# A change to a kernel

A Trainium2 kernel in raw Bass. Each change is traced through the code before it is run; then its result is given, and at the end why.

## The inputs

From the reference program:

~~~python
D_MODEL = 1024
BATCH = 1
SEQ = 512
DEPTH = 2
DEC_BATCH = 1
DEC_SEQ = 32
PAST_LEN = 256
CHUNK = 64
Q_BLOCK = 128
H_A = 4
D_A = D_MODEL // 16
DV_A = 2 * D_A
ATT_WIDTH = H_A * DV_A
H_M = 4
D_M = D_MODEL // 16
ML_WIDTH = H_M * D_M
CONV_CH = D_MODEL // 4
CONV_K = 3
MIX_WIDTH = ATT_WIDTH + ML_WIDTH + CONV_CH
H_X = 4
D_X = D_MODEL // H_X
N_MEM = 256
D_FF = -(-8 * D_MODEL // (3 * 256)) * 256
NUM_BUCKETS = 32
MAX_DISTANCE = 128
EPS = 1e-6
IN_WIDTHS = (H_A * 2 * D_A, H_A * 2 * D_A, H_A * DV_A, ML_WIDTH, ML_WIDTH, ML_WIDTH, ML_WIDTH, H_M, H_M, CONV_CH, CONV_CH, CONV_CH)
IN_COLS = sum(IN_WIDTHS)
kernel_name = 'hybrid_streaming_encoder_step'
~~~

The reference program's inputs, by name, type and shape:

~~~text
x_prompt: float32 [1, 512, 1024]
x_sample: float32 [1, 32, 1024]
mem_prompt: float32 [1, 256, 1024]
cache_att_k: float32 [2, 1, 256, 4, 128]
cache_att_v: float32 [2, 1, 256, 4, 128]
cache_mem_k: float32 [2, 1, 256, 4, 256]
cache_mem_v: float32 [2, 1, 256, 4, 256]
state_mlstm_C: float32 [2, 1, 4, 64, 64]
state_mlstm_n: float32 [2, 1, 4, 64]
state_mlstm_m: float32 [2, 1, 4]
state_conv: float32 [2, 1, 2, 256]
norm_mix: float32 [2, 1024]
w_in: float32 [2, 1024, 3336]
mlstm_gate_bias: float32 [2, 2, 4]
conv_w: float32 [2, 3, 256]
lambda_params: float32 [2, 4, 64]
norm_att_heads: float32 [2, 512]
norm_mlstm_heads: float32 [2, 256]
w_out: float32 [2, 1024, 1024]
norm_cross: float32 [2, 1024]
w_cq: float32 [2, 1024, 1024]
w_ck: float32 [2, 1024, 1024]
w_cv: float32 [2, 1024, 1024]
w_co: float32 [2, 1024, 1024]
norm_ffn: float32 [2, 1024]
w_gate: float32 [2, 1024, 2816]
w_up: float32 [2, 1024, 2816]
w_down: float32 [2, 2816, 1024]
rel_bias: float32 [32, 4]
norm_final: float32 [1024]
~~~

## The kernel

This version passes the check below. Parts that the changes do not touch are left out, as marked.

~~~python
import math
from contextlib import ExitStack
import concourse.bass as bass
import numpy as np
from concourse import mybir
F32 = mybir.dt.float32
F32R = mybir.dt.float32r
I32 = mybir.dt.int32
ALU = mybir.AluOpType
ACT = mybir.ActivationFunctionType
AX = mybir.AxisListType
P = 128
D = 1024
KT = D // P
SEQ, DEC, PAST, N_MEM = 512, 32, 256, 256
DEPTH = 2
T = SEQ + DEC
HALF = T // 2
HALVES = ((0, HALF), (HALF, T))
H_A, D_A, DV_A = 4, 64, 128
H_M, D_M, L_M = 4, 64, 64
NC_M = SEQ // L_M + 1
TM = NC_M * L_M
HC = H_M * NC_M
H_X, D_X = 4, 256
D_FF = 2816
FT = D_FF // P
FFH = FT // 2
EPS = 1e-6
MASKED = -1e30
BIAS_SCALE = 8.0
NQ = SEQ // P
OFF = {}
# ... lines 34 to 38 left out
ML_FILL = [("qa", 1), ("ka", 1)]
ATT_FILL = [("va", 1), ("ck", 0), ("qa", 2), ("ka", 2), ("va", 2), ("qa", 3), ("ka", 3), ("va", 3),
            ("ck", 1), ("cv", 0), ("ck", 2), ("ck", 3), ("cv", 1)]
TAIL_FILL = [("ck", 4), ("ck", 5)]
CROSS_FILL = [[("cq", 2), ("cq", 3), ("cv", 2)], [("cq", 4), ("cq", 5), ("ck", 6), ("ck", 7)],
              [("cq", 6), ("cq", 7), ("cv", 3)]]
FINISHED = (4, 5, 0, 1, 2, 3)
KORD = (0, 1, 4, 5, 6, 7, 2, 3)
C_ID, C_ANTI, C_BLK, C_MASK, C_SEL, C_CHUNK, C_HOT = 0, 128, 256, 384, 448, 704, 713
C_ALL = C_HOT + 640
RAW, LA = 3, 1
NHL = LA + 1
# ... lines 51 to 72 left out
    units, tiles, steps = [], [], []
# ... lines 74 to 85 left out
        for n, (w, r0, nk, c0, k0) in enumerate(parts):
# ... lines 87 to 104 left out
        for n, (before, behind) in enumerate(phases):
# ... lines 106 to 170 left out
    def residual(kind, m0=0):
        for m in range(m0, KT):
            steps.extend(tile(kind, m))
            if m and kind != "down0":
                steps.append(("stat", (kind, m - 1)))
        if kind != "down0":
            steps.append(("stat", (kind, KT - 1)))
# ... lines 178 to 216 left out
def banks_of(kind, j):
    banks = {"params": (0,), "norm_sum": (2,), "norm": (2, 3), "rows_last": (1,), "rows_carry": (2,), "rows_turn": (0,),
             "ml_score": (0, 1, 2, 3), "ml_turn": (0, 1, 2, 3), "ml_state": (0, 2), "ml_out": (1, 3), "a_turn": (0, 1, 2, 3), "a_score": (0, 1), "a_prob": (2,), "a_mix": (3,),
             "mk_turn": (3,), "f_sum": (2,), "f_scale": (2, 3), "x_keys": (3,), "x_prob": (2,), "x_mix": (2, 3)}
    if kind == "x_score":
        return (job(j) % 2,)
    return banks.get(kind, ())
def job(j):
    return (NQ + 1) * j[0] + j[1]
class Plan:
    def __init__(self):
        self.units, self.tiles, self.steps, self.early = build_units()
# ... lines 229 to 240 left out
PLAN = Plan()
SUMS = [step for step in PLAN.steps if step[0] in ("norm_sum", "f_sum")]
INS = ["x_prompt", "x_sample", "mem_prompt", "cache_att_k", "cache_att_v", "cache_mem_k", "cache_mem_v",
# ... lines 244 to 246 left out
OUTS = [("y_prompt", (1, SEQ, D)), ("y_sample", (1, DEC, D)),
# ... lines 248 to 254 left out
EVEN_ODD = ((0, D_M), (D_M, P))
def ml_blocks(b):
    return [(b, c) for c in range(NC_M - 1)] if b < 2 else [(0, NC_M - 1), (1, NC_M - 1)]
def att_shape(i):
    return (P, P * i, P * (i + 1)) if i < NQ else (DEC, SEQ, PAST + DEC)
def hybrid_streaming_encoder_step(nc, dram, out):
    ctx = ExitStack()
    with ctx:
        ctx.enter_context(nc.allow_non_contiguous_dma(reason="a few short rows of parameters and states"))
        def sb(name, shape, dt=F32):
            return ctx.enter_context(nc.sbuf_tensor(name, shape, dt))
        def sem(name):
            return ctx.enter_context(nc.semaphore(name))
# ... lines 268 to 270 left out
        raw = sb("raw", [P, RAW, KT, P])
# ... lines 272 to 275 left out
        bias8 = sb("bias8", [P, H_A, SEQ])
        const = sb("const", [P, C_HOT])
# ... lines 278 to 312 left out
        def region(name, shape, dt=F32, at=None):
            words = int(np.prod(shape[1:]))
            if at is None:
                at = top[0]
                top[0] += (words + 7) // 8 * 8
            assert at + words <= size, (name, at + words, size)
            return nc.alloc_sbuf_tensor_at(name, shape, dt, offset=base + 4 * at)
        FW = FFH * T
# ... lines 321 to 384 left out
        hot = region("hot", [32, 640])
        rb = region("rb", [32, H_A])
        trow = region("trow", [H_A, 640])
        y_st = region("y_st", [P, NQ + 1, D], at=0)
        y_tmp = region("y_tmp", [P, 2, T], at=(NQ + 1) * D)
        g_next, g_cross, g_ffn = par[:, 0:8], par[:, 8:16], par[:, 16:24]
        g_att, g_ml, w_conv = par[:, 24:28], par[:, 28:30], par[:, 30:36]
        def bank(name):
            return ctx.enter_context(nc.psum_tensor(name, [P, 512], F32))
        proj = [[bank(f"proj{s}{h}") for h in range(2)] for s in range(2)]
        wk = [bank(f"work{b}") for b in range(4)]
        raw_in = [sem(f"raw_in{r}") for r in range(RAW)]
        split_hi, split_lo = sem("split_hi"), sem("split_lo")
        unit_done = sem("unit_done")
        slot_free = [sem(f"slot_free{s}") for s in range(2)]
        full = [sem(f"full{b}") for b in range(4)]
        free = [sem(f"free{b}") for b in range(4)]
        params_in, bias_in, rows_spread = sem("params_in"), sem("bias_in"), sem("rows_spread")
        root_ready = sem("root_ready")
# ... lines 404 to 423 left out
        sems = [*raw_in, split_hi, split_lo, unit_done, *slot_free, *full, *free, params_in, bias_in, rows_spread, root_ready, xn_hi_s, xn_lo_s, xg_hi_s, xg_lo_s, sq_ready, sq_added, head_sq, pads_set,
                o_sig, biased, ls_in, ls_out, scan_done, carry_done, gate_in, gate_exp, diag_done, conv_done, lam_sums,
                lam_exp, lam_done, ml_exp, ml_dec, ml_h, *past_in, a_neg, a_exp, a_ready, *xmem_in, x_negd, x_exp, x_ready,
                xo_hi_s, hid_in, g_act_s, hid_hi_s, hid_lo_s, k_stored, mk_stored, mv_stored, *v_stored, stored, own_dve,
                own_act]
        units, tiles, steps = PLAN.units, PLAN.tiles, PLAN.steps
        def mixers_stored(e):
            e.wait_ge(stored, 16 * 10)
            e.wait_ge(k_stored, 32 * H_A)
            for r in range(2):
                e.wait_ge(v_stored[r], 32 * (H_A // 2))
        def head_tile(k):
            return att_o[:, k, :] if k < H_A else mq[:, k - H_A, 0:T] if k < 6 else oc[:, k - 6, :]
        def next_operand(name):
            return {"out": (g_cross, xg_hi, xg_lo), "co": (g_ffn, xg_hi, xg_lo), "down1": (g_next, xn_hi, xn_lo)}[name]
        def stat_at(j):
            return KT * ("out", "co", "down1").index(j[0]) + j[1]
        def to_split(n, a, b):
            pair = units[n]["kind"] in ("out", "co")
            if pair and units[n]["j"] == 0 and b == KT:
                return [n + LA + 1]
            return [n + LA] if a == 0 and not (pair and units[n]["j"] == 1) else []
        def memory_stored(e):
            e.wait_ge(mk_stored, 16 * H_X)
            e.wait_ge(mv_stored, 16)
        def wide(w):
            return w.rearrange("p k c -> p (k c)").rearrange("p (k c) -> p k c", c=2 * P)
        def token_sums(pe, bank, x, columns):
            n = columns.shape[-1]
            for t in range(NQ):
                nc.tensor.matmul(bank[:, n * t:n * t + n], x[:, P * t:P * t + P], columns, start=True, stop=True)
            return nc.tensor.matmul(bank[0:DEC, n * NQ:n * NQ + n], x[:, SEQ:T], columns, start=True, stop=True)
        def inverse_root(v, settle, n):
            x, w, r = ms[:, 0:n], ms_work[:, 0:n], root[:, 0:n]
            settle(v.tensor_scalar(w.bitcast(I32), x.bitcast(I32), 1, None, ALU.logical_shift_right))
            settle(v.tensor_scalar(r.bitcast(I32), w.bitcast(I32), -1, 0x5F3759DF, ALU.mult, ALU.add))
            for step in range(3):
                settle(v.tensor_tensor(w, x, r, ALU.mult))
                settle(v.scalar_tensor_tensor(out=w, in0=w, scalar=-0.5, in1=r, op0=ALU.mult, op1=ALU.mult))
                last = v.scalar_tensor_tensor(out=r, in0=w, scalar=1.5, in1=r, op0=ALU.add, op1=ALU.mult)
                if step < 2:
                    settle(last)
            return last
        def tile_full(e, kind, j):
            e.wait_ge(unit_done, PLAN.tile_of[kind, j][1] + 1)
        def tile_read(e, kind, j):
            n = PLAN.tile_of[kind, j][0]
            e.wait_ge(slot_free[n % 2], PLAN.slot_freed[n])
        def bank_full(e, kind, j, b):
            e.wait_ge(full[b], PLAN.fills[kind, j, b])
        def bank_read(e, kind, j, b):
            e.wait_ge(free[b], PLAN.fills[kind, j, b])
        def banks_free(e, kind, j, banks=None):
            for b in banks_of(kind, j) if banks is None else banks:
                if PLAN.filled_before[kind, j][b]:
                    e.wait_ge(free[b], PLAN.filled_before[kind, j][b])
        names = ("p_id", "p_small", "p_tab", "p_m", "p_row", "p_hk", "p_set", "p_gt", "p_gc", "p_xs", "p_xsc", "p_xt", "p_xc",
                 "p_sq", "p_add", "p_xh", "p_tr", "p_tc", "p_mt", "p_mh", "p_ml", "p_bm", "p_bc")
        (p_id, p_small, p_tab, p_m, p_row, p_hk, p_set, p_gt, p_gc, p_xs, p_xsc, p_xt, p_xc,
         p_sq, p_add, p_xh, p_tr, p_tc, p_mt, p_mh, p_ml, p_bm, p_bc) = (sem(n) for n in names)
        p_x = [sem(f"p_x{h}") for h in range(2)]
        mem_bank = (proj[0][1], proj[1][1], wk[1], wk[3])
        bias_bank = (wk[0], wk[2], proj[0][0], proj[1][0])
        with nc.Block() as block:
            @block.sync
            def _(sp):
                x = dram["x_prompt"].rearrange("o (t p) d -> p (o t) d", p=P)
                sp.dma_start(const[:, 0:P], dram["consts"][:, 0:P]).then_inc(p_id, 16)
                sp.dma_start(g_in[:], dram["norm_mix"][0].rearrange("(k p) -> k p", p=P)).then_inc(p_small, 16)
                sp.dma_start(x_in[0:DEC, NQ, :], dram["x_sample"][0]).then_inc(p_small, 16)
                for h in range(2):
                    c = slice(D // 2 * h, D // 2 * (h + 1))
                    sp.dma_start(x_in[:, 0:NQ, c], x[:, :, c]).then_inc(p_x[h], 16)
                sp.dma_start(hot[:], dram["consts"][0:32, C_HOT:C_ALL]).then_inc(p_tab, 16)
                sp.dma_start(rb[:], dram["rel_bias"]).then_inc(p_tab, 16)
                sp.dma_start(const[:, P:C_HOT], dram["consts"][:, P:C_HOT]).then_inc(p_tab, 16)
                sp.dma_start(m_in[:], dram["mem_prompt"].rearrange("o (t p) d -> p (o t) d", p=P)).then_inc(p_m, 16)
                sp.wait_ge(p_tc, 2)
                sp.dma_start(dram["by_distance"], trow[:]).then_inc(p_row, 16)
                sp.wait_ge(p_row, 16)
                shifted = bass.AP(tensor=dram["by_distance"].tensor, offset=0, ap=[[1, P], [640, H_A], [1, SEQ]])
                sp.dma_start(hankel[:], shifted).then_inc(p_hk, 16)
            @block.tensor
            def _(pe):
                tp = nc.tensor.transpose
                pe.wait_ge(p_id, 16)
                pe.wait_ge(p_small, 32)
                tp(wk[2][:, 0:KT], g_in[:], ident[0:KT, 0:KT]).then_inc(p_gt, 1)
                for k in range(KT):
                    last = tp(wk[0][:, DEC * k:DEC * k + DEC], x_in[0:DEC, NQ, P * k:P * k + P], ident[0:DEC, 0:DEC])
                last.then_inc(p_xs, 1)
                for k in range(KT):
                    if k % (KT // 2) == 0:
                        pe.wait_ge(p_x[k // (KT // 2)], 16)
                    if k >= 2:
                        pe.wait_ge(p_xc, k - 1)
                    for t in range(NQ):
                        last = tp(proj[k % 2][0][:, P * t:P * t + P], x_in[:, t, P * k:P * k + P], ident)
                    last.then_inc(p_xt, 1)
                    if k == 3:
                        pe.wait_ge(p_tab, 48)
                        nc.tensor.matmul(wk[1][0:H_A, 0:512], rb[:], hot[:, 0:512], start=True, stop=True).then_inc(p_tr, 1)
                        nc.tensor.matmul(wk[3][0:H_A, 0:P], rb[:], hot[:, 512:640], start=True, stop=True).then_inc(p_tr, 1)
                pe.wait_ge(p_m, 16)
                pe.wait_ge(p_tc, 2)
                for n in range(KT // 2):
                    for k in (0, 1):
                        for t in range(2):
                            last = tp(mem_bank[n][:, N_MEM * k + P * t:N_MEM * k + P * t + P],
                                      m_in[:, t, P * (2 * n + k):P * (2 * n + k) + P], ident)
                    last.then_inc(p_mt, 1)
                pe.wait_ge(p_hk, 16)
                pe.wait_ge(p_xc, KT)
                for h in range(H_A):
                    nc.tensor.matmul(bias_bank[h][:], const[:, C_ANTI:C_ANTI + P], hankel[:, h, :], start=True, stop=True).then_inc(p_bm, 1)
            @block.scalar
            def _(act):
                af = nc.scalar.activation
                act.wait_ge(p_xsc, 1)
                act.wait_ge(p_gc, 1)
                for k in range(KT):
                    act.wait_ge(p_xt, k + 1)
                    af(xT[:, k, 0:SEQ], proj[k % 2][0][:], ACT.Copy).then_inc(p_xc, 1)
                    act.wait_ge(p_xc, k + 1)
                    if k >= 3:
                        act.wait_ge(p_add, k - 2)
                    af(sq[:, k % 2, :] if k else ssum[:], xT[:, k, :], ACT.Square).then_inc(p_sq, 1)
                    af(xn_hi[:, k, :], xT[:, k, :], ACT.Copy, scale=g_first[:, k:k + 1]).then_inc(p_xh, 1)
                for n in range(KT // 2):
                    act.wait_ge(p_mt, n + 1)
                    af(mem_hi[:, 2 * n:2 * n + 2, :], mem_bank[n][:].rearrange("p (k t) -> p k t", k=2), ACT.Copy).then_inc(p_mh, 1)
                for h in range(H_A):
                    act.wait_ge(p_bm, h + 1)
                    af(bias8[:, h, :], bias_bank[h][:], ACT.Copy, scale=BIAS_SCALE).then_inc(p_bc, 1)
            @block.gpsimd
            def _(pool):
                nc.gpsimd.memset(w_hi[:, 0].bitcast(F32), 0.0)
                nc.gpsimd.memset(w_lo[:, 0].bitcast(F32), 0.0)
                nc.gpsimd.memset(ones[:], 1.0).then_inc(p_set, 1)
            @block.vector
            def _(dve):
                v = nc.vector
                v.memset(ms[:], 1.0)
                v.memset(one_t[:], 1.0)
                dve.wait_ge(p_gt, 1)
                v.tensor_copy(g_first[:], wk[2][:, 0:KT]).then_inc(p_gc, 1)
                dve.wait_ge(p_xs, 1)
                v.tensor_copy(xT[:, :, SEQ:T], wk[0][:, 0:KT * DEC].rearrange("p (k t) -> p k t", k=KT)).then_inc(p_xsc, 1)
                dve.wait_ge(p_gc, 1)
                for k in range(KT):
                    if k == 4:
                        dve.wait_ge(p_tr, 1)
                        v.tensor_copy(trow[:, 0:512], wk[1][0:H_A, 0:512]).then_inc(p_tc, 1)
                        dve.wait_ge(p_tr, 2)
                        v.tensor_copy(trow[:, 512:640], wk[3][0:H_A, 0:P]).then_inc(p_tc, 1)
                    dve.wait_ge(p_xh, k + 1)
                    v.scalar_tensor_tensor(out=xn_lo[:, k, :], in0=xT[:, k, :], scalar=g_first[:, k:k + 1],
                                           in1=xn_hi[:, k, :].bitcast(F32), op0=ALU.mult, op1=ALU.subtract)
                    if k:
                        dve.wait_ge(p_sq, k + 1)
                        if k >= 2:
                            dve.wait_ge(p_add, k - 1)
                        v.tensor_tensor(ssum[:], ssum[:], sq[:, k % 2, :], ALU.add).then_inc(p_add, 1)
                for n in range(KT // 2):
                    dve.wait_ge(p_mh, n + 1)
                    v.tensor_tensor(mem_lo[:, 2 * n:2 * n + 2, :], mem_bank[n][:].rearrange("p (k t) -> p k t", k=2),
                                    mem_hi[:, 2 * n:2 * n + 2, :].bitcast(F32), ALU.subtract).then_inc(p_ml, 1)
                dve.wait_ge(p_bc, H_A)
                v.memset(bias8[0:64, :, SEQ - 64:SEQ], MASKED)
        nc.all_engine_barrier()
        with nc.Fori(0, DEPTH) as L:
            with nc.Block() as block:
                @block.sync
                def _(sp):
                    def load(dst, src, s):
                        sp.dma_start(dst, src).then_inc(s, 16)
                    def weights(n):
                        if n < len(units):
                            u, r = units[n], n % RAW
                            if n >= RAW:
                                sp.wait_ge(split_lo, n - RAW + 1)
                            w = of(u["w"]).rearrange("l (k p) n -> p (l k) n", p=P)
                            dst = wide(raw[:, r]) if u["m"] > P else raw[:, r, 0:u["nk"], 0:u["m"]]
                            load(dst, w[:, u["r0"]:u["r0"] + u["nk"], u["c0"]:u["c0"] + u["m"]], raw_in[r])
                    def of(name):
                        return dram[name][bass.ds(L, 1)]
                    def to(name):
                        return out[name][bass.ds(L, 1)]
                    def load_past(h):
                        r = h % 2
                        load(past_k[:, r], of("cache_att_k").rearrange("l b (t p) h d -> p (l b t) h d", p=P)[:, :, h, :], past_in[r])
                        load(past_v[:, r], of("cache_att_v").rearrange("l b (t p) h d -> p (l b t) h d", p=P)[:, :, h, :], past_in[r])
                    def load_memory(h):
                        r = h % 2
                        load(xk_raw[:, r], of("cache_mem_k").rearrange("l b (t p) h d -> p (l b t) h d", p=P)[:, :, h, :], xmem_in[r])
                        load(xv[:, r], of("cache_mem_v").rearrange("l b (t p) h d -> p (l b t) h d", p=P)[:, :, h, :], xmem_in[r])
                    weights(0)
                    load(gb[:], of("mlstm_gate_bias").rearrange("l q h -> h (l q)"), bias_in)
                    weights(1)
                    weights(2)
                    for n, (name, k) in enumerate((("norm_next", 8), ("norm_cross", 8), ("norm_ffn", 8), ("norm_att_heads", 4), ("norm_mlstm_heads", 2))):
                        r0 = (0, 8, 16, 24, 28)[n]
                        load(par_in[r0:r0 + k, :], of(name).rearrange("l (k p) -> (l k) p", p=P), params_in)
                    load(par_in[30:36, :], of("conv_w").rearrange("l j (k p) -> (l j k) p", p=P), params_in)
                    load(lam_in[:], of("lambda_params").rearrange("l j d -> l (j d)").broadcast_to([P, 256]), params_in)
                    load(lam_c[:], of("lam_consts").broadcast_to([P, 2]), params_in)
# ... lines 630 to 694 left out
                            bank_read(sp, kind, j, 3)
                            load(to("p_mem_k").rearrange("l b (t p) h d -> p (l b t) h d", p=P)[:, :, j, :], mk_st[:], mk_stored)
                        elif kind == "x_mix" and j[1] == 1 and j[0] + 2 < H_X:
                            bank_full(sp, kind, j, 3)
                            bank_full(sp, kind, j, 2)
                            load_memory(j[0] + 2)
                    sp.wait_ge(stored, 16 * n_stored)
                    sp.wait_ge(k_stored, 32 * H_A)
                    sp.wait_ge(mk_stored, 16 * H_X)
                    sp.wait_ge(mv_stored, 16)
                    for r in range(2):
                        sp.wait_ge(v_stored[r], 32 * (H_A // 2))
                @block.tensor
                def _(pe):
# ... lines 709 to 729 left out
                    def project(n, k_from, k_to):
                        u = units[n]
                        kind, t = u["kind"], u["tile"]
                        if k_from == 0:
                            pe.wait_ge(split_lo, n + 1)
                            if u["first"] and t >= 2:
                                pe.wait_ge(slot_free[t % 2], PLAN.slot_freed[t - 2])
# ... lines 737 to 762 left out
                    for kind, j in steps:
# ... lines 764 to 791 left out
                        elif kind == "rows_last":
                            pe.wait_ge(scan_done, 1)
                            mm(wk[1][0:1, 0:HC], rows[:, 3, 63:64], ident[0:HC, 0:HC], start=True, stop=True)
                            mm(wk[1][0:1, 64:64 + HC], rows[:, 6, 63:64], ident[0:HC, 0:HC], start=True, stop=True).then_inc(full[1], 1)
                        elif kind == "rows_carry":
                            pe.wait_ge(carry_done, 1)
                            mm(wk[2][0:HC, 0:1], rown[0:1, 0:HC], one_t[0:1, 0:1], start=True, stop=True).then_inc(full[2], 1)
                        elif kind == "rows_turn":
                            pe.wait_ge(gate_exp, 3)
# ... lines 801 to 806 left out
                            def spread(bank, q, more):
                                if j < 2:
                                    return mm(bank[:, 0:w], const[0:HC, C_SEL + P * j:C_SEL + P * j + P],
                                              diag[:, q, 0:8, :], start=True, stop=not more)
                                for n in range(2):
                                    last = mm(bank[:, L_M * n:L_M * n + L_M], const[0:HC, C_SEL + P * n:C_SEL + P * n + P],
                                              diag[:, q, 8, :], start=True, stop=not more)
                                    if more:
                                        last = mm(bank[:, L_M * n:L_M * n + L_M], ident, const[:, C_MASK:C_MASK + L_M],
                                                  start=False, stop=True)
                                return last
# ... lines 818 to 937 left out
                        elif kind == "f_sum":
                            pe.wait_ge(head_sq, FINISHED.index(j) + 1)
                            token_sums(pe, wk[2], sq[:, 0, :], ones[:, 0:1] if j < H_A else const[:, C_BLK:C_BLK + P:D_M]).then_inc(full[2], 1)
                        elif kind == "x_keys":
                            pe.wait_ge(xmem_in[j % 2], 32 * (j // 2 + 1))
# ... lines 943 to 978 left out
                def _(act):
                    af = nc.scalar.activation
                    own = [0]
                    def settle(ins):
                        own[0] += 1
                        ins.then_inc(own_act, 1)
                        act.wait_ge(own_act, own[0])
                    def split(n):
                        if n < len(units):
                            act.wait_ge(raw_in[n % RAW], 16 * (n // RAW + 1))
                            if n >= NHL:
                                act.wait_ge(unit_done, n - NHL + 1)
                            u = units[n]
                            if u["kind"] == "gates":
                                src = raw[:, n % RAW, :, 0:8].rearrange("p k (q h) -> p k q h", q=2)
                                dst = w_hi[:, n % NHL, :, 0:64].rearrange("p k (q h) -> p k q h", q=2)[:, :, :, 0:H_M]
                                for q in range(2):
                                    last = af(dst[:, :, q, :], src[:, :, q, :], ACT.Copy)
                                last.then_inc(split_hi, 1)
                            else:
                                nt = u["nk"] * u["m"] // P
                                af(w_hi[:, n % NHL, 0:nt, :], raw[:, n % RAW, 0:nt, :], ACT.Copy).then_inc(split_hi, 1)
                    def evacuate(n):
                        u = units[n]
# ... lines 1003 to 1005 left out
                        if kind == "ck":
                            act.wait_ge(unit_done, n + 1)
                            af(mkT[:, j, :], proj[u["slot"]][0][:, 0:N_MEM], ACT.Copy).then_inc(slot_free[u["slot"]], 1)
                        elif kind == "cv":
                            act.wait_ge(unit_done, n + 1)
                            for tt in range(2):
                                af(mv[:, tt, D_X * j:D_X * j + D_X], proj[u["slot"]][tt][:, 0:D_X], ACT.Copy).then_inc(slot_free[u["slot"]], 1)
                        elif (kind, j) == ("o", 1):
                            tile_read(act, "o", 0)
# ... lines 1015 to 1021 left out
                        elif kind == "up":
                            act.wait_ge(hid_in, j + 1)
                            af(hid_hi[:, j % FFH, :], hid[:, j % 2, :], ACT.Copy).then_inc(hid_hi_s, 1)
                    for n in range(LA):
                        split(n)
                    for kind, j in steps:
# ... lines 1028 to 1036 left out
                        elif kind == "norm":
                            bank_full(act, kind, j, 2)
                            af(rstd[:, SEQ:T], wk[2][:, 0:DEC], ACT.Copy).then_inc(free[2], 1)
                            bank_full(act, kind, j, 3)
                            af(rstd[:, 0:SEQ], wk[3][:], ACT.Copy).then_inc(free[3], 1)
                        elif kind == "stat":
                            (name, k), g, hi, q = j, *next_operand(j[0])[:2], stat_at(j)
# ... lines 1044 to 1049 left out
                            else:
                                if k >= 3 or q >= KT:
                                    act.wait_ge(sq_added, (KT - 1) * (q // KT) + max(k - 2, 0))
                                af(sq[:, k % 2, :], xT[:, k, :], ACT.Square).then_inc(sq_ready, 1)
                            af(hi[:, k, :], xT[:, k, :], ACT.Copy, scale=g[:, k:k + 1]).then_inc(xg_hi_s, 1)
                        elif (kind, j) == ("rows_scan", 0):
                            act.wait_ge(ls_in, 1)
                            settle(af(rows[:, 2, :], rows[:, 2, :], ACT.Exp))
                            af(rows[:, 2, :], rows[:, 2, :], ACT.Ln, bias=one_t[0:HC, :]).then_inc(ls_out, 1)
                        elif kind == "rows_carry":
                            act.wait_ge(gate_in, 1)
                            af(rows[:, 9, :], rows[:, 7, :], ACT.Exp, bias=m36[:], scale=-1.0).then_inc(gate_exp, 1)
                            af(rows[:, 10, :], rows[:, 8, :], ACT.Exp, scale=-1.0).then_inc(gate_exp, 1)
                            af(rows[:, 11, :], rows[:, 4, :], ACT.Exp, bias=rows[:, 12, 63:64]).then_inc(gate_exp, 1)
                        elif kind == "lam":
                            act.wait_ge(lam_sums, 1)
                            af(lam_s[:], lam_s[:], ACT.Exp).then_inc(lam_exp, 1)
                        elif kind == "ml_score":
# ... lines 1068 to 1070 left out
                            bank_full(act, kind, j, 2)
                            af(fl[:, 0:w, :], wk[2][:, 0:L_M * w].rearrange("p (n t) -> p n t", t=L_M), ACT.Copy).then_inc(free[2], 1)
                        elif kind == "ml_turn":
                            per = len(ml_blocks(j)) // 2
                            for b in range(2):
                                bank_full(act, kind, j, b)
                                src = wk[b][0:L_M, 0:P * per].rearrange("p (n e v) -> p n e v", e=2, v=D_M)
                                af(v_ml[0:D_M, per * b:per * b + per, :], src[:, :, 0, :], ACT.Copy)
                                af(v_ml[D_M:P, per * b:per * b + per, :], src[:, :, 1, :], ACT.Copy).then_inc(free[b], 1)
                        elif kind == "a_turn":
                            h, r = j, j % 2
# ... lines 1082 to 1085 left out
                            bank_full(act, kind, j, 1)
                            af(k_st[:, 0:NQ, :], wk[1][:].rearrange("p (t d) -> p t d", t=NQ), ACT.Copy).then_inc(free[1], 1)
                            bank_full(act, kind, j, 2)
                            af(vtok_a[0:DEC, r, NQ, :], wk[2][0:DEC, 0:P], ACT.Copy)
                            af(k_st[0:DEC, NQ, :], wk[2][0:DEC, P:2 * P], ACT.Copy).then_inc(free[2], 1)
                        elif kind == "a_exp":
                            m, q0, nk = att_shape(j[1])
# ... lines 1093 to 1155 left out
                def _(dve):
                    v = nc.vector
                    own = [0]
                    def settle(ins):
                        own[0] += 1
                        ins.then_inc(own_dve, 1)
                        dve.wait_ge(own_dve, own[0])
                    def split(n):
                        if n < len(units):
                            dve.wait_ge(split_hi, n + 1)
                            u, r, s = units[n], n % RAW, n % NHL
                            if u["kind"] == "gates":
                                for q in range(2):
                                    dst = slice(32 * q, 32 * q + H_M)
                                    last = v.tensor_tensor(w_lo[:, s, :, dst], raw[:, r, :, H_M * q:H_M * q + H_M],
                                                           w_hi[:, s, :, dst].bitcast(F32), ALU.subtract)
                                last.then_inc(split_lo, 1)
                            else:
                                nt = u["nk"] * u["m"] // P
                                v.tensor_tensor(w_lo[:, s, 0:nt, :], raw[:, r, 0:nt, :],
                                                w_hi[:, s, 0:nt, :].bitcast(F32), ALU.subtract).then_inc(split_lo, 1)
# ... lines 1177 to 1181 left out
                        def scaled(dst, by=1.0, rows=slice(0, P)):
                            for h, (a, b) in enumerate(HALVES):
                                src = proj[s][h][rows, 0:HALF]
                                if by == 1.0:
                                    last = v.tensor_tensor(dst[:, a:b], src, rstd[rows, a:b], ALU.mult)
                                else:
                                    last = v.scalar_tensor_tensor(out=dst[:, a:b], in0=src, scalar=by, in1=rstd[rows, a:b],
                                                                  op0=ALU.mult, op1=ALU.mult)
                                last.then_inc(slot_free[s], 1)
                            return last
# ... lines 1192 to 1258 left out
                    def roots(kind, j, width, heads):
                        n = (NQ + 1) * heads
                        m = n - heads
                        v.tensor_scalar(ms[:, 0:m], wk[2][:, 0:m], 1.0 / width, EPS, ALU.mult, ALU.add)
                        v.tensor_scalar(ms[0:DEC, m:n], wk[2][0:DEC, m:n], 1.0 / width, EPS, ALU.mult, ALU.add).then_inc(free[2], 1)
                        bank_read(dve, kind, j, 2)
                        inverse_root(v, settle, n).then_inc(root_ready, 1)
                    def scan(path, op):
                        for n, (a, b) in enumerate(zip(path, path[1:])):
                            d = 1 << n
                            v.tensor_copy(rows[:, b, 0:d], rows[:, a, 0:d])
                            settle(v.tensor_tensor(rows[:, b, d:L_M], rows[:, a, d:L_M], rows[:, a, 0:L_M - d], op))
                    for n in range(LA):
                        split(n)
                    for kind, j in steps:
# ... lines 1274 to 1324 left out
                            def at(o, c):
                                return rown[:, o:o + HC].rearrange("o (h c) -> o h c", c=NC_M)[:, :, c]
# ... lines 1327 to 1399 left out
                            def update(n, before, after, final):
                                for x, bk, c in ((0, 0, slice(L_M * n, L_M * n + L_M)), (1, 2, slice(n, n + 1))):
                                    if before is None:
                                        last = v.tensor_copy(after[x], wk[bk][:, c])
                                    else:
                                        last = v.scalar_tensor_tensor(out=after[x], in0=before[x], scalar=dec[:, n:n + 1],
                                                                      in1=wk[bk][:, c], op0=ALU.mult, op1=ALU.add)
                                    if final:
                                        last.then_inc(free[bk], 1)
                                if not final:
                                    settle(last)
# ... lines 1411 to 1417 left out
                        elif kind == "ml_out":
# ... lines 1419 to 1422 left out
                            settle(v.scalar_tensor_tensor(out=dn[:, 0:w, :], in0=ps[3], scalar=-1.0, in1=fl[:, 0:w, :],
                                                          op0=ALU.mult, op1=ALU.max))
                            v.tensor_tensor(dn[:, 0:w, :], dn[:, 0:w, :], ps[3], ALU.max).then_inc(free[3], 1)
                            bank_read(dve, kind, j, 3)
                            settle(v.reciprocal(dn[:, 0:w, :], dn[:, 0:w, :]))
# ... lines 1428 to 1444 left out
                        elif kind == "a_score":
# ... lines 1446 to 1453 left out
                            for c in range(2):
                                bank_full(dve, kind, j, c)
                                v.tensor_tensor_reduce(s_a[0:m, p2, c, 0:nk], wk[c][0:m, 0:nk], bs, D_A ** -0.5, -3e38,
                                                       ALU.add, ALU.max, s_max[0:m, p2, c:c + 1]).then_inc(free[c], 1)
                            for c in range(2):
                                bank_read(dve, kind, j, c)
# ... lines 1460 to 1477 left out
                        elif kind == "f_scale":
                            g = g_att[:, j:j + 1] if j < H_A else g_ml[:, j - H_A:j - H_A + 1]
                            for b, (c0, c1) in ((2, (SEQ, T)), (3, (0, SEQ))):
                                bank_full(dve, kind, j, b)
                                x = head_tile(j)[:, c0:c1]
                                v.scalar_tensor_tensor(out=x, in0=x, scalar=g, in1=wk[b][:, 0:c1 - c0], op0=ALU.mult, op1=ALU.mult).then_inc(free[b], 1)
                        elif kind == "f_split":
                            dve.wait_ge(xn_hi_s, KORD.index(j) + 1)
# ... lines 1486 to 1499 left out
                        elif kind == "x_mix":
                            k = 2 * j[0] + j[1]
                            dve.wait_ge(xo_hi_s, 2 * k + 1)
                            v.tensor_tensor(xn_lo[:, k, 0:SEQ], wk[3][:, 0:SEQ], xn_hi[:, k, 0:SEQ].bitcast(F32), ALU.subtract).then_inc(free[3], 1)
                            dve.wait_ge(xo_hi_s, 2 * k + 2)
                            v.tensor_tensor(xn_lo[:, k, SEQ:T], wk[2][:, 0:DEC], xn_hi[:, k, SEQ:T].bitcast(F32), ALU.subtract).then_inc(free[2], 1)
            nc.gpsimd.sem_clear(range(sems[0].num, sems[-1].num + 1))
            nc.all_engine_barrier()
        names = ("e_sum", "e_own", "e_root", "e_xg", "e_t", "e_y", "e_out")
        e_sum, e_own, e_root, e_xg, e_t, e_y, e_out = (sem(n) for n in names)
        with nc.Block() as block:
            @block.scalar
            def _(act):
                for k in range(KT):
                    if k >= 2:
                        act.wait_ge(e_t, k - 1)
                    nc.scalar.activation(y_tmp[:, k % 2, :], xT[:, k, :], ACT.Copy, scale=g_next[:, k:k + 1]).then_inc(e_xg, 1)
            @block.tensor
            def _(pe):
                token_sums(pe, wk[2], ssum, ones[:, 0:1]).then_inc(e_sum, 1)
                for k in range(KT):
                    pe.wait_ge(e_xg, k + 1)
                    if k >= 2:
                        pe.wait_ge(e_y, k - 1)
                    for t in range(NQ):
                        nc.tensor.transpose(proj[k % 2][0][:, P * t:P * t + P], y_tmp[:, k % 2, P * t:P * t + P], ident)
                    nc.tensor.transpose(wk[k % 2][0:DEC, 0:P], y_tmp[:, k % 2, SEQ:T], ident).then_inc(e_t, 1)
            @block.vector
            def _(dve):
                v = nc.vector
                own = [0]
                def settle(ins):
                    own[0] += 1
                    ins.then_inc(e_own, 1)
                    dve.wait_ge(e_own, own[0])
                dve.wait_ge(e_sum, 1)
                n = NQ + 1
                v.tensor_scalar(ms[:, 0:NQ], wk[2][:, 0:NQ], 1.0 / D, EPS, ALU.mult, ALU.add)
                settle(v.tensor_scalar(ms[0:DEC, NQ:n], wk[2][0:DEC, NQ:n], 1.0 / D, EPS, ALU.mult, ALU.add))
                settle(inverse_root(v, settle, n))
                for k in range(KT):
                    dve.wait_ge(e_t, k + 1)
                    c = slice(P * k, P * k + P)
                    v.tensor_scalar(y_st[0:DEC, NQ, c], wk[k % 2][0:DEC, 0:P], root[0:DEC, NQ:n], None, ALU.mult)
                    v.tensor_tensor(y_st[:, 0:NQ, c], proj[k % 2][0][:].rearrange("p (t d) -> p t d", t=NQ),
                                    root[:, 0:NQ, None].broadcast_to([P, NQ, P]), ALU.mult).then_inc(e_y, 1)
            @block.sync
            def _(sp):
                for n in range(2):
                    sp.wait_ge(e_y, KT // 2 * (n + 1))
                    c = slice(D // 2 * n, D // 2 * (n + 1))
                    sp.dma_start(out["y_prompt"].rearrange("o (t p) d -> p (o t) d", p=P)[:, :, c], y_st[:, 0:NQ, c]).then_inc(e_out, 16)
                    sp.dma_start(out["y_sample"][0][:, c], y_st[0:DEC, NQ, c]).then_inc(e_out, 16)
                sp.wait_ge(e_out, 64)
def kernel(**inputs):
    import concourse.bacc as bacc
    from concourse.bass_utils import run_bass_kernel_spmd
    nc = bacc.Bacc("TRN2", target_bir_lowering=False, num_devices=1)
    arrays, dram, out = {}, {}, {}
    consts, lam_consts = build_constants()
    given = {n: np.ascontiguousarray(inputs[n]) for n in INS} | {"consts": consts, "lam_consts": lam_consts}
    given["norm_next"] = np.concatenate([given["norm_mix"][1:], given["norm_final"][None]])
    for name, a in given.items():
        arrays[f"in_{name}"] = a
        dram[name] = nc.dram_tensor(f"in_{name}", a.shape, mybir.dt.from_np(a.dtype), kind="ExternalInput").ap()
    dram["by_distance"] = nc.dram_tensor("by_distance", (H_A, 640), F32).ap()
    for name, shape in OUTS:
        out[name] = nc.dram_tensor(f"out_{name}", shape, F32, kind="ExternalOutput").ap()
    hybrid_streaming_encoder_step(nc, dram, out)
    r = run_bass_kernel_spmd(nc, [arrays], core_ids=[0])
    return tuple(r.results[0][f"out_{name}"] for name, _ in OUTS)
~~~

## The check

Each version is built for the chip and then run in the instruction-level simulator with its race detector on. The run must end, and the outputs must be finite and agree with the reference within bounds. A version can fail by a data race, a semaphore race, a deadlock, NaN or inf, wrong values, a read of memory that it has not written, or a refusal by the build. The simulator fills memory that was never written with NaN and refuses most reads of bytes that still belong to an earlier tile.

## Change 1, to the kernel above

~~~diff
--- before.py
+++ after.py
@@ -394,6 +394,7 @@
         proj = [[bank(f"proj{s}{h}") for h in range(2)] for s in range(2)]
         wk = [bank(f"work{b}") for b in range(4)]
         raw_in = [sem(f"raw_in{r}") for r in range(RAW)]
+        ahead = [sem(f"ahead{r}") for r in range(RAW)]
         split_hi, split_lo = sem("split_hi"), sem("split_lo")
         unit_done = sem("unit_done")
         slot_free = [sem(f"slot_free{s}") for s in range(2)]
@@ -477,6 +478,11 @@
             for b in banks_of(kind, j) if banks is None else banks:
                 if PLAN.filled_before[kind, j][b]:
                     e.wait_ge(free[b], PLAN.filled_before[kind, j][b])
+        assert DEPTH == 2
+        def first_weights(sp, n, layer):
+            u = units[n]
+            w = dram[u["w"]][bass.ds(layer, 1)].rearrange("l (k p) n -> p (l k) n", p=P)
+            sp.dma_start(raw[:, n, 0:u["nk"], 0:u["m"]], w[:, :, u["c0"]:u["c0"] + u["m"]]).then_inc(ahead[n], 16)
         names = ("p_id", "p_small", "p_tab", "p_m", "p_row", "p_hk", "p_set", "p_gt", "p_gc", "p_xs", "p_xsc", "p_xt", "p_xc",
                  "p_sq", "p_add", "p_xh", "p_tr", "p_tc", "p_mt", "p_mh", "p_ml", "p_bm", "p_bc")
         (p_id, p_small, p_tab, p_m, p_row, p_hk, p_set, p_gt, p_gc, p_xs, p_xsc, p_xt, p_xc,
@@ -491,13 +497,15 @@
                 sp.dma_start(const[:, 0:P], dram["consts"][:, 0:P]).then_inc(p_id, 16)
                 sp.dma_start(g_in[:], dram["norm_mix"][0].rearrange("(k p) -> k p", p=P)).then_inc(p_small, 16)
                 sp.dma_start(x_in[0:DEC, NQ, :], dram["x_sample"][0]).then_inc(p_small, 16)
+                sp.dma_start(hot[:], dram["consts"][0:32, C_HOT:C_ALL]).then_inc(p_tab, 16)
+                sp.dma_start(rb[:], dram["rel_bias"]).then_inc(p_tab, 16)
                 for h in range(2):
                     c = slice(D // 2 * h, D // 2 * (h + 1))
                     sp.dma_start(x_in[:, 0:NQ, c], x[:, :, c]).then_inc(p_x[h], 16)
-                sp.dma_start(hot[:], dram["consts"][0:32, C_HOT:C_ALL]).then_inc(p_tab, 16)
-                sp.dma_start(rb[:], dram["rel_bias"]).then_inc(p_tab, 16)
-                sp.dma_start(const[:, P:C_HOT], dram["consts"][:, P:C_HOT]).then_inc(p_tab, 16)
+                sp.dma_start(const[:, P:C_HOT], dram["consts"][:, P:C_HOT]).then_inc(p_hk, 16)
                 sp.dma_start(m_in[:], dram["mem_prompt"].rearrange("o (t p) d -> p (o t) d", p=P)).then_inc(p_m, 16)
+                for n in range(RAW):
+                    first_weights(sp, n, 0)
                 sp.wait_ge(p_tc, 2)
                 sp.dma_start(dram["by_distance"], trow[:]).then_inc(p_row, 16)
                 sp.wait_ge(p_row, 16)
@@ -512,6 +520,9 @@
                 for k in range(KT):
                     last = tp(wk[0][:, DEC * k:DEC * k + DEC], x_in[0:DEC, NQ, P * k:P * k + P], ident[0:DEC, 0:DEC])
                 last.then_inc(p_xs, 1)
+                pe.wait_ge(p_tab, 32)
+                nc.tensor.matmul(wk[1][0:H_A, 0:512], rb[:], hot[:, 0:512], start=True, stop=True).then_inc(p_tr, 1)
+                nc.tensor.matmul(wk[3][0:H_A, 0:P], rb[:], hot[:, 512:640], start=True, stop=True).then_inc(p_tr, 1)
                 for k in range(KT):
                     if k % (KT // 2) == 0:
                         pe.wait_ge(p_x[k // (KT // 2)], 16)
@@ -520,10 +531,6 @@
                     for t in range(NQ):
                         last = tp(proj[k % 2][0][:, P * t:P * t + P], x_in[:, t, P * k:P * k + P], ident)
                     last.then_inc(p_xt, 1)
-                    if k == 3:
-                        pe.wait_ge(p_tab, 48)
-                        nc.tensor.matmul(wk[1][0:H_A, 0:512], rb[:], hot[:, 0:512], start=True, stop=True).then_inc(p_tr, 1)
-                        nc.tensor.matmul(wk[3][0:H_A, 0:P], rb[:], hot[:, 512:640], start=True, stop=True).then_inc(p_tr, 1)
                 pe.wait_ge(p_m, 16)
                 pe.wait_ge(p_tc, 2)
                 for n in range(KT // 2):
@@ -532,7 +539,7 @@
                             last = tp(mem_bank[n][:, N_MEM * k + P * t:N_MEM * k + P * t + P],
                                       m_in[:, t, P * (2 * n + k):P * (2 * n + k) + P], ident)
                     last.then_inc(p_mt, 1)
-                pe.wait_ge(p_hk, 16)
+                pe.wait_ge(p_hk, 32)
                 pe.wait_ge(p_xc, KT)
                 for h in range(H_A):
                     nc.tensor.matmul(bias_bank[h][:], const[:, C_ANTI:C_ANTI + P], hankel[:, h, :], start=True, stop=True).then_inc(p_bm, 1)
@@ -552,9 +559,6 @@
                 for n in range(KT // 2):
                     act.wait_ge(p_mt, n + 1)
                     af(mem_hi[:, 2 * n:2 * n + 2, :], mem_bank[n][:].rearrange("p (k t) -> p k t", k=2), ACT.Copy).then_inc(p_mh, 1)
-                for h in range(H_A):
-                    act.wait_ge(p_bm, h + 1)
-                    af(bias8[:, h, :], bias_bank[h][:], ACT.Copy, scale=BIAS_SCALE).then_inc(p_bc, 1)
             @block.gpsimd
             def _(pool):
                 nc.gpsimd.memset(w_hi[:, 0].bitcast(F32), 0.0)
@@ -570,12 +574,11 @@
                 dve.wait_ge(p_xs, 1)
                 v.tensor_copy(xT[:, :, SEQ:T], wk[0][:, 0:KT * DEC].rearrange("p (k t) -> p k t", k=KT)).then_inc(p_xsc, 1)
                 dve.wait_ge(p_gc, 1)
+                dve.wait_ge(p_tr, 1)
+                v.tensor_copy(trow[:, 0:512], wk[1][0:H_A, 0:512]).then_inc(p_tc, 1)
+                dve.wait_ge(p_tr, 2)
+                v.tensor_copy(trow[:, 512:640], wk[3][0:H_A, 0:P]).then_inc(p_tc, 1)
                 for k in range(KT):
-                    if k == 4:
-                        dve.wait_ge(p_tr, 1)
-                        v.tensor_copy(trow[:, 0:512], wk[1][0:H_A, 0:512]).then_inc(p_tc, 1)
-                        dve.wait_ge(p_tr, 2)
-                        v.tensor_copy(trow[:, 512:640], wk[3][0:H_A, 0:P]).then_inc(p_tc, 1)
                     dve.wait_ge(p_xh, k + 1)
                     v.scalar_tensor_tensor(out=xn_lo[:, k, :], in0=xT[:, k, :], scalar=g_first[:, k:k + 1],
                                            in1=xn_hi[:, k, :].bitcast(F32), op0=ALU.mult, op1=ALU.subtract)
@@ -588,6 +591,9 @@
                     dve.wait_ge(p_mh, n + 1)
                     v.tensor_tensor(mem_lo[:, 2 * n:2 * n + 2, :], mem_bank[n][:].rearrange("p (k t) -> p k t", k=2),
                                     mem_hi[:, 2 * n:2 * n + 2, :].bitcast(F32), ALU.subtract).then_inc(p_ml, 1)
+                for h in range(H_A):
+                    dve.wait_ge(p_bm, h + 1)
+                    v.tensor_scalar(bias8[:, h, :], bias_bank[h][:], BIAS_SCALE, None, ALU.mult).then_inc(p_bc, 1)
                 dve.wait_ge(p_bc, H_A)
                 v.memset(bias8[0:64, :, SEQ - 64:SEQ], MASKED)
         nc.all_engine_barrier()
@@ -617,10 +623,7 @@
                         r = h % 2
                         load(xk_raw[:, r], of("cache_mem_k").rearrange("l b (t p) h d -> p (l b t) h d", p=P)[:, :, h, :], xmem_in[r])
                         load(xv[:, r], of("cache_mem_v").rearrange("l b (t p) h d -> p (l b t) h d", p=P)[:, :, h, :], xmem_in[r])
-                    weights(0)
                     load(gb[:], of("mlstm_gate_bias").rearrange("l q h -> h (l q)"), bias_in)
-                    weights(1)
-                    weights(2)
                     for n, (name, k) in enumerate((("norm_next", 8), ("norm_cross", 8), ("norm_ffn", 8), ("norm_att_heads", 4), ("norm_mlstm_heads", 2))):
                         r0 = (0, 8, 16, 24, 28)[n]
                         load(par_in[r0:r0 + k, :], of(name).rearrange("l (k p) -> (l k) p", p=P), params_in)
@@ -698,6 +701,9 @@
                             bank_full(sp, kind, j, 3)
                             bank_full(sp, kind, j, 2)
                             load_memory(j[0] + 2)
+                    for n in range(RAW):
+                        sp.wait_ge(split_lo, max(m for m in range(len(units)) if m % RAW == n) + 1)
+                        first_weights(sp, n, DEPTH - 1 - L)
                     sp.wait_ge(stored, 16 * n_stored)
                     sp.wait_ge(k_stored, 32 * H_A)
                     sp.wait_ge(mk_stored, 16 * H_X)
@@ -985,7 +991,10 @@
                         act.wait_ge(own_act, own[0])
                     def split(n):
                         if n < len(units):
-                            act.wait_ge(raw_in[n % RAW], 16 * (n // RAW + 1))
+                            if n < RAW:
+                                act.wait_ge(ahead[n], (L + 1) * 16)
+                            else:
+                                act.wait_ge(raw_in[n % RAW], 16 * (n // RAW))
                             if n >= NHL:
                                 act.wait_ge(unit_done, n - NHL + 1)
                             u = units[n]
@@ -1551,6 +1560,8 @@
                     sp.dma_start(out["y_prompt"].rearrange("o (t p) d -> p (o t) d", p=P)[:, :, c], y_st[:, 0:NQ, c]).then_inc(e_out, 16)
                     sp.dma_start(out["y_sample"][0][:, c], y_st[0:DEC, NQ, c]).then_inc(e_out, 16)
                 sp.wait_ge(e_out, 64)
+                for s in ahead:
+                    sp.wait_ge(s, 16 * (DEPTH + 1))
 def kernel(**inputs):
     import concourse.bacc as bacc
     from concourse.bass_utils import run_bass_kernel_spmd
~~~

### Trace

1. The diff, hunk by hunk.
- Three semaphores `ahead[0..2]` are allocated directly after `raw_in` and before `split_hi`.
- `first_weights(sp, n, layer)` loads unit n into `raw[:, n, ...]` and increments `ahead[n]` by 16.
- Prologue sync: `hot` and `rb` move ahead of the x loads (`p_tab`). The rest of `const` now increments `p_hk`. Three `first_weights` for layer 0 follow `m_in`.
- Prologue tensor: the two `rb`/`hot` matmuls into `wk[1]`, `wk[3]` move before the x transposes. `p_tab` becomes 32 and `p_hk` becomes 32.
- Prologue scalar: the four `bias8` copies go.
- Prologue vector: the `trow` copies move before the k loop, and four `tensor_scalar` into `bias8` are added.
- Loop sync: `weights(0..2)` go. At the end, three waits on `split_lo` and three `first_weights(sp, n, DEPTH - 1 - L)` are added.
- Loop scalar: `split` waits on `ahead[n]` at `(L + 1) * 16` for n < 3, else on `raw_in` at `16 * (n // RAW)`.
- Epilogue sync: each `ahead` is waited for at 48.

2. Do the `p_tab` and `p_hk` counts hold? Two DMAs now increment `p_tab`, total 32, and the wait is 32, the whole sum. `p_hk` receives 16 from `const[:, P:C_HOT]` and 16 from `hankel`, and PE waits for 32 before reading `C_ANTI`. The full total proves both landed. The prologue reads no other column of `const` beyond P: `ident` is assumed to be the first 128 columns, loaded under `p_id`.

3. Does the moved table lookup deadlock or collide? PE waits for `p_id`, `p_small` 32, then `p_tab` 32; SP issues those loads without waiting. The matmuls write `wk[1]` and `wk[3]`, while DVE at that time reads `wk[2]` and `wk[0]`: different banks. DVE waits for `p_tr` 1, then 2, and copies to `trow` with `p_tc` 2. SP waits for `p_tc` 2 after having issued everything PE needs. PE's `mem_bank` reuse of `wk[1]`, `wk[3]` still follows `pe.wait_ge(p_tc, 2)`. The x transposes alternate `proj[0][0]` and `proj[1][0]`, with `p_xc` guarding reuse at k = 2 and up to `p_xc` 6 at k = 7. DVE's k loop follows the `trow` copies; Act at k = 3 needs `p_add` 1, which DVE supplies once past `p_tr` 2. No cycle.

4. Is `bias8` on the Vector engine legal and ordered? The operand is one fp32 PSUM input, the output SBUF, the scalar an immediate. PE fills `bias_bank` = `wk[0]`, `wk[2]`, `proj[0][0]`, `proj[1][0]` after `p_xc` 8. Act's copy increments of `p_xc` come after its waits on `p_xsc` and `p_gc`, so DVE's earlier reads of `wk[0]` and `wk[2]` are finished. DVE waits `p_bm` h+1 per head. The following `memset` overlaps `bias8` bytes just written, and `dve.wait_ge(p_bc, H_A)` stands between. Closed.

5. Who writes `raw` before the first read in layer 0? Prologue DMAs write `raw[:, 0..2]`; `raw` is its own `sb` tensor, separate from `region`. Act in layer 0 waits `ahead[n]` >= 16 before reading. DVE's `split` reads `raw` after `split_hi` n+1, which follows Act. The printed `u` fields `nk`, `m`, `c0` of the first three units come from `build_units`, left out; nothing is concluded from them.

6. Do the `raw_in` counts shift correctly? Slot 0 receives unit 3 as its first counted DMA: n = 3 gives 16 * 1 = 16; n = 6 gives 32. The old first load no longer counts, so the drop by one is right. `weights(n)` for n >= 3 waits `split_lo` n-2, so slot 0's unit 0 has been read by both engines.

7. Are the loop-end refills ordered after the last readers? For each slot SP waits `split_lo` at the largest m with m % 3 == n, plus 1. DVE's subtraction for that m is the last reader of the slot, and Act's read precedes it. The overwrite is ordered. Layers: L = 0 loads layer 1; L = 1 loads layer 0, unused but in bounds.

8. What values does `ahead` take, and does anything else touch it? Intended: 16 after the prologue, 32 after layer 0's end, 48 after layer 1's. The loop ends with `nc.gpsimd.sem_clear(range(sems[0].num, sems[-1].num + 1))`. `sems` begins with `*raw_in` and ends with `own_act`. The list omits `ahead`, but the clear is by number range, not by list. `ahead` is allocated between `raw_in[2]` and `split_hi`. With numbers handed out in order, as a clear covering exactly `raw_in[0]` to `own_act` presumes, raw_in is b..b+2, ahead b+3..b+5, split_hi b+6. So the clear resets `ahead`.

9. Is that clear ordered with the increments? At the end of L = 0, SP issues three `first_weights` and then waits for `stored`, `k_stored`, `mk_stored`, `mv_stored` and `v_stored`. None of these is `ahead`. The Trainium skill's DMA page says completion is not FIFO per issuing engine, and only the full count, not a part of it, means that the data has landed. Leaving the block therefore proves only that the loads were issued. GpSimd then clears b+3..b+5 while up to 16 increments per semaphore may still be arriving. Nothing orders increment and clear: some part of the 16 may land before, some after.

10. What follows in layer 1? Act waits `ahead[0]` >= 32. If the clear lands last, the value is 0; if first, it is 16; partial landings lie between. SP's next increment of `ahead[0]` comes only at the end of layer 1, after a `split_lo` wait that depends on Act's `split`. So 32 cannot be reached in any ordering: Act would stall at its first `split`, and PE, DVE and SP behind it. The epilogue's 48 is likewise unreachable. This stall is certain under sequential numbering, but it comes after the clear.

11. Correction of emphasis to step 10: the hang needs execution to go past the clear of layer 0. With the race detector on, the clear itself against the outstanding DMA increments is met earlier, since the unordered pair exists on every schedule, whether or not the DMAs happen to have finished.

12. Remaining places. The wait value `(L + 1) * 16` and the index `DEPTH - 1 - L` are expressions of the loop register; `L` is already used in `bass.ds(L, 1)`, and the language lowers such expressions to register operations. The negated form is not shown elsewhere, a small uncertainty. The prologue increments to `ahead` are waited for by Act in layer 0, so they do not meet the clear. The `gb` load stays on `bias_in`.

13. Weighing. The bias and table moves close, as do the slot reuse and the `raw_in` counts. The fault is the placement of `ahead` inside the cleared number range: the first event is the clear at the end of layer 0, unordered with the three prefetches' increments; the second is the stall of Act on 32. The forecast is a semaphore race, with a hang as the next most likely report.

Verdict before the run: it fails with a semaphore race (chance of passing: 4 in 100).

### Result

The version failed with a semaphore race.

~~~text
SemaphoreRace: Pool (I-11791) clears semaphore 103:ahead0 from 32 to 0 but is not ordered after these increments of it, which may then land after it:
  SP (I-1194) (incremented it to 32)
~~~

## Trying a fix

Steps 8 and 9 found this: Pool's `sem_clear` (I-11791) takes `ahead0`, number 103, from 32 to 0, unordered with SP's I-1194, the layer-0 prefetch. Allocating all three `ahead` before `raw_in` puts them below the cleared range and keeps counts 16, 32, 48.

~~~diff
--- before.py
+++ after.py
@@ -394,6 +394,6 @@
         proj = [[bank(f"proj{s}{h}") for h in range(2)] for s in range(2)]
         wk = [bank(f"work{b}") for b in range(4)]
+        ahead = [sem(f"ahead{r}") for r in range(RAW)]
         raw_in = [sem(f"raw_in{r}") for r in range(RAW)]
-        ahead = [sem(f"ahead{r}") for r in range(RAW)]
         split_hi, split_lo = sem("split_hi"), sem("split_lo")
         unit_done = sem("unit_done")
~~~

The clear starts at `raw_in[0]`, so it no longer touches `ahead`. Each later increment follows Act's wait for the previous total through `split_lo`, so the waits for 16, 32 and 48 hold. No semaphore is added. The remaining risk is a fault that the first clear hid: layer 1's use of `(L + 1) * 16`, the layer index, or the epilogue. The prefetch spans the barrier, but Act waits for it before reading `raw`. A pass is likely. Chance of passing: 92 in 100.

The patched version passed the check.

The run confirms that moving `ahead` below `raw_in` removes the race and that the counts 16, 32 and 48 are reached in the simulator; the patched version was not run on a chip. This cures the fault and gives up no overlap and no part of the change. Allocating `ahead` after `own_act`, the last name in `sems`, should also mend it if numbers are handed out in order; the line that allocates `own_act` is left out here, and that placement was not run. No run tested the moved table lookup or the `bias8` copies alone.

## Why change 1 failed

A clear must be ordered after the increments it wipes: that is the rule in the checker's message. The DMA page of the Trainium skill adds that only the full count, not a part of it, means that a DMA's data has landed. Before the change the clear was safe from this race because `ahead` did not exist.

A chip would be harmed by the code's own arithmetic: after the clear `ahead[0]` can reach at most 16, while Act in layer 1 waits for 32 and SP's next load that increments it depends on Act. That hang was not run.

The trace in hindsight. Steps 8 and 9 decided it: the clear goes by number range, and SP's closing waits leave `ahead` out. Step 8 presumed numbers handed out in order; the message bears out that `ahead0` lay in the range.

Step 3 is false in "after having issued everything PE needs": PE also waits for `p_hk` 32, and the 16 of it from the `hankel` load are issued only after `p_tc` 2 and `p_row` 16. There is still no cycle, since the two `p_tr` matmuls that feed `p_tc` come before that wait.

The patched version does not have the hang of step 10, since `ahead` there keeps its count. Step 12's doubt about `DEPTH - 1 - L` is settled as far as the simulator goes: the patched version keeps it. Step 2's `ident` and step 5's unit fields rested on left-out lines.

To carry over. When a change adds a semaphore to a kernel that clears a range of semaphore numbers on each loop trip, check where its allocation puts its number, not only whether the list names it. Inside the range, every increment must be ordered against the clear, before it or after it; a count that must live across trips has to lie outside the range.
